# A change to a kernel

A Trainium2 kernel in raw Bass. Each change is traced through the code before it is run; then its result is given, and at the end why.

## The inputs

From the reference program:

~~~python
D_MODEL = 1024
BATCH = 1
SEQ = 256
DEPTH = 2
CHUNK = 64
N_MIXERS = 2
N_SSM_LAYERS = (DEPTH + N_MIXERS - 1) // N_MIXERS
N_ATTN_LAYERS = DEPTH // N_MIXERS
SSM_GROUP = 16
SSM_GROUPS = D_MODEL // SSM_GROUP
SSM_STATE = 64
DT_MIN = 1e-3
DT_MAX = 1e-1
DIFF_HEAD_DIM = 64
DIFF_HEADS = D_MODEL // (2 * DIFF_HEAD_DIM)
V_HEAD_DIM = 2 * DIFF_HEAD_DIM
ROPE_THETA = 10000.0
Q_BLOCK = 128
N_EXPERT_GROUPS = 4
EXPERTS_PER_GROUP = 8
TOP_K = 2
D_EXPERT = D_MODEL // 4
EPS = 1e-6
kernel_name = "hybrid_s5_diffattn_hiermoe_stream"
_drawn_inputs = setup_inputs
def setup_inputs(seed: int = 0) -> dict:
    key = jax.random.key(seed)
    ks = jax.random.split(key, 32)
    f32 = jnp.float32
    def nrm(k, shape, scale):
        return jax.random.normal(k, shape, f32) * scale
    NA, NB, L = N_SSM_LAYERS, N_ATTN_LAYERS, DEPTH
    G, P, HG = SSM_GROUPS, SSM_STATE, SSM_GROUP
    NG, NE, F = N_EXPERT_GROUPS, EXPERTS_PER_GROUP, D_EXPERT
    D = D_MODEL
    n_idx = jnp.arange(P, dtype=f32)
    return {
        'x': nrm(ks[0], (BATCH, SEQ, D), 1.0),
        'norm_mix_g': 1.0 + nrm(ks[1], (L, D), 0.02),
        'norm_ffn_g': 1.0 + nrm(ks[2], (L, D), 0.02),
        'final_norm_g': 1.0 + nrm(ks[3], (D,), 0.02),
        'ssm_w_in': nrm(ks[4], (NA, D, D), D ** -0.5),
        'ssm_lam_re': -0.5 + nrm(ks[5], (NA, G, P), 0.01),
        'ssm_lam_im': math.pi * n_idx + nrm(ks[6], (NA, G, P), 0.01),
        'ssm_log_dt': jax.random.uniform(ks[7], (NA, G), f32, math.log(DT_MIN), math.log(DT_MAX)),
        'ssm_b_re': nrm(ks[8], (NA, G, P, HG), (0.5 / HG) ** 0.5),
        'ssm_b_im': nrm(ks[9], (NA, G, P, HG), (0.5 / HG) ** 0.5),
        'ssm_c_re': nrm(ks[10], (NA, G, HG, P), (0.5 / P) ** 0.5),
        'ssm_c_im': nrm(ks[11], (NA, G, HG, P), (0.5 / P) ** 0.5),
        'ssm_d': nrm(ks[12], (NA, D), 1.0),
        'ssm_w_glu': nrm(ks[13], (NA, D, 2 * D), D ** -0.5),
        'attn_w_qkv': nrm(ks[14], (NB, D, 3 * D), D ** -0.5),
        'attn_lambda_q1': nrm(ks[15], (NB, DIFF_HEAD_DIM), 0.1),
        'attn_lambda_k1': nrm(ks[16], (NB, DIFF_HEAD_DIM), 0.1),
        'attn_lambda_q2': nrm(ks[17], (NB, DIFF_HEAD_DIM), 0.1),
        'attn_lambda_k2': nrm(ks[18], (NB, DIFF_HEAD_DIM), 0.1),
        'attn_subln_g': 1.0 + nrm(ks[19], (NB, V_HEAD_DIM), 0.02),
        'attn_w_o': nrm(ks[20], (NB, D, D), D ** -0.5),
        'moe_w_router_group': nrm(ks[21], (L, D, NG), D ** -0.5),
        'moe_b_router_group': nrm(ks[22], (L, NG), 0.01),
        'moe_w_router_expert': nrm(ks[23], (L, D, NG, NE), D ** -0.5),
        'moe_b_router_expert': nrm(ks[24], (L, NG, NE), 0.01),
        'moe_w_gate': nrm(ks[25], (L, NG, NE, D, F), D ** -0.5),
        'moe_w_up': nrm(ks[26], (L, NG, NE, D, F), D ** -0.5),
        'moe_w_down': nrm(ks[27], (L, NG, NE, F, D), F ** -0.5),
    }
def setup_inputs(seed=0):
    import zlib
    import numpy as np
    out = dict(_drawn_inputs(seed))
    spreads = {}
    factors = {'final_norm_g': 3.013, 'ssm_lam_re': 8.0, 'attn_subln_g': 3.108}
    for name, (base, spread) in spreads.items():
        noise = np.random.default_rng([zlib.crc32(name.encode()), seed]).standard_normal(out[name].shape)
        drawn = base * np.exp(spread * noise) if base else spread * noise
        out[name] = __import__('jax').numpy.asarray(drawn.astype(out[name].dtype))
    for name, factor in factors.items():
        out[name] = (out[name] * factor).astype(out[name].dtype)
    return out
~~~

## The kernel

This version passes the check below. Parts that the changes do not touch are left out, as marked.

~~~python
import math
from contextlib import ExitStack
import numpy as np
import concourse.bass as bass
from concourse import mybir
F32 = mybir.dt.float32
I32 = mybir.dt.int32
BF16 = mybir.dt.bfloat16
ALU = mybir.AluOpType
ACT = mybir.ActivationFunctionType
AX = mybir.AxisListType
P = 128
D = 1024
T = 256
TT = T // P
KD = D // P
# ... lines 17 to 22 left out
SEG = 8
# ... lines 24 to 27 left out
E = NG * NE
QE = 4
NQ = E // QE
SLOTS = 32
# ... lines 32 to 42 stand in the diff
C_BEFORE = C_ID + P
C_ONES = C_BEFORE + P // 2
C_MINUS = C_ONES + P // 2
C_SLOT = C_MINUS + P // 2
C_SKIP = C_SLOT + T + SLOTS
C_ROPE = C_SKIP + PC
C_STEP = C_ROPE + TT * 4 * 32
C_UPTO = C_STEP + NQ * 7
C_TURN = C_UPTO + 9 * 8
# ... lines 52 to 65 stand in the diff
    c = np.zeros((P, C_N), np.float32)
    i = np.arange(P)
    c[:, C_ID:C_ID + P] = np.eye(P)
    ones = np.full((P, P), 0x3F80, np.uint16)
# ... lines 70 to 78 left out
    for tt in range(TT):
        c[:, C_ROPE + 128 * tt:C_ROPE + 128 * (tt + 1)] = rope[tt]
    c[:, C_STEP:C_STEP + NQ * 7] = np.tile(SLOTS * np.arange(1, 8), NQ)
# ... lines 82 to 84 left out
def spread(ap, axis, n):
    a = ap.unsqueeze(axis)
    shape = list(a.shape)
    shape[axis] = n
    return a.to_broadcast(shape)
def build(nc, a, out):
    with ExitStack() as ctx:
# ... lines 92 to 94 left out
        def sem(name):
            return ctx.enter_context(nc.semaphore(name))
        ring = sb("ring", [P, UNITS, UNIT])
        x = sb("x", [P, TT, D])
        xr = sb("xr", [P, TT, KD, P])
        hT = sb("hT", [P, KD, T])
        gains = sb("gains", [P, 2, D])
# ... lines 102 to 104 left out
        small = sb("small", [P, 64])
        cum = [sb(f"cum{l}", [P, 17], I32) for l in range(2)]
        work = sb("work", [P, 18560])
        ps = ctx.enter_context(nc.psum_tensor("ps", [P, 8, 512], F32))
        ident = con[:, C_ID:C_ID + P]
        before = con[:, C_BEFORE:C_ONES].bitcast(BF16)
        ones = con[:, C_ONES:C_MINUS].bitcast(BF16)
        minus = con[:, C_MINUS:C_SLOT].bitcast(BF16)
        def part(off, n):
            return work[:, off:off + n]
        Fw = part(0, 4096).rearrange("p (r c) -> p r c", r=PAIRS)
        W2 = part(4096, 8192).rearrange("p (i r c) -> p i r c", i=2, r=PAIRS)
        X = part(12288, 64 * M).rearrange("p (i l r h) -> p i l r h", i=2, l=SEG, r=PAIRS)
# ... lines 118 to 134 left out
        bb1 = xr[:, 1, :, :].rearrange("p k q -> p (k q)")
# ... lines 136 to 150 left out
        t3 = xr[:, 0, 0:4, :].rearrange("p k q -> p (k q)")
        t4 = xr[:, 0, 4:8, :].rearrange("p k q -> p (k q)")
        scanP, scanQ = (hT[:, 4 * n:4 * n + 4, :].rearrange("p k t -> p (k t)") for n in range(2))
        powers_ps = ps[:, 6, 0:480].rearrange("p (i j r) -> p i j r", i=3, j=5)
        second_ps = ps[:, 7, :]
        lam_ps = ps[:, 3, 0:128].rearrange("p (n r) -> p n r", n=4)
        sig = part(2048, 1024).rearrange("p (n c) -> p n c", n=2)
# ... lines 158 to 166 stand in the diff
        sel = part(o, 128).bitcast(BF16).rearrange("p (a s) -> p a s", a=TT)
        o += 128
        scw = part(o, 256).rearrange("p (a s) -> p a s", a=TT)
# ... lines 170 to 176 left out
        o += 512
        lowest = part(o, 1024)
        o += 1024
# ... lines 180 to 185 stand in the diff
        o += 1024
        lg = part(o, 72).rearrange("p (a n) -> p a n", a=TT)
        o += 72
# ... lines 189 to 196 left out
        items = part(o, 2 * ITEMS + NQ).bitcast(I32)
        o += 2 * ITEMS + NQ
# ... lines 199 to 207 left out
        at = part(9216, 512)
# ... lines 209 to 214 left out
        Pb = xr[:].rearrange("p a k q -> p a (k q)").rearrange("p b (i n) -> p b i n", i=2)
        atT = gains[:, 0, :].rearrange("p (b n) -> p b n", b=2)
# ... lines 217 to 219 left out
        s_d = sem("d_in")
        s_con, s_x, s_lam, s_bc, s_router, s_gain0, s_gains, s_gain, s_att = (
            sem(n) for n in ("con_in", "x_in", "lam_in", "bc_in", "router_in", "gain0_in", "gains_in", "gain_in", "att_in"))
        landed = [sem(f"landed{u}") for u in range(SLOTN)]
        out_done = sem("out_done")
# ... lines 225 to 230 stand in the diff
        lam_ready, lam_psum, c_psum, c_ready = (sem(n) for n in ("lam_ready", "lam_psum", "c_psum", "c_ready"))
        cleared, half_clear, rest_clear, warm = sem("cleared"), sem("half_clear"), sem("rest_clear"), sem("warm")
        u_done, u4_ready, u4_late = sem("u_done"), sem("u4_ready"), sem("u4_late")
        w1_ready, w1_first, w2_ready, w1_turned, w1T_ready = (
            sem(n) for n in ("w1_ready", "w1_first", "w2_ready", "w1_turned", "w1T_ready"))
        part_ready = sem("part_ready")
        k_done, k_ready, f_ready, v_done = (sem(n) for n in ("k_done", "k_ready", "f_ready", "v_done"))
        v_kept_x, v_kept_late = sem("v_kept_x"), sem("v_kept_late")
        bbar_ready, block_b, pow_ready = sem("bbar_ready"), sem("block_b"), sem("pow_ready")
        state = sem("state")
        y_done, gelu_ready, g_turned, g_ready = (sem(n) for n in ("y_done", "gelu_ready", "g_turned", "g_ready"))
        glu_done, sig_ready, glu_prod = sem("glu_done"), sem("sig_ready"), sem("glu_prod")
        logits_done, gate_sub, gate_exp, mask_ready, pos_done, cum_ready = (
            sem(n) for n in ("logits_done", "gate_sub", "gate_exp", "mask_ready", "pos_done", "cum_ready"))
        sel_ready, scw_ready, gathered, xg_ready = (sem(n) for n in ("sel_ready", "scw_ready", "gathered", "xg_ready"))
        gate_done, gu_done, sil_ready, hid_ready, turned = (
# ... lines 247 to 253 stand in the diff
        scores_done, peak_ready, exp_ready, att_ready, att_turned, attT_ready, av_done = (
            sem(n) for n in ("scores_done", "peak_ready", "exp_ready", "att_ready", "att_turned", "attT_ready", "av_done"))
        osq, ovar, oroot, o_ready, o_turned, oT_ready, wo_done = (
            sem(n) for n in ("osq", "ovar", "oroot", "o_ready", "o_turned", "oT_ready", "wo_done"))
        final_ready = sem("final_ready")
        places = [ring[:, u, :] for u in range(UNITS)] + [part(10208, UNIT), part(10208 + UNIT, UNIT), part(6112, UNIT)]
# ... lines 260 to 265 stand in the diff
        def slot_of(i):
            return plan[i][0]
        def landing(i):
            slot, _, count = plan[i]
            return landed[slot], count
        def unit(l, q, j):
            return 56 * l + 6 * q + j
        total_S = [ps[:, 2 * tt:2 * tt + 2, :].rearrange("p b n -> p (b n)") for tt in range(TT)]
        MOST = 2 * MAXPASS * NQ
        def passes_of(eng, l, q):
            return (eng.value_load(cum[l][0:1, q + NQ:q + NQ + 1], min_val=0, max_val=MOST),
                    eng.value_load(cum[l][0:1, q:q + 1], min_val=1, max_val=MAXPASS))
        def passes_through(eng, l, q=NQ - 1):
            return eng.value_load(cum[l][0:1, NQ + q + 1:NQ + q + 2], min_val=1, max_val=MOST)
        def first_item(eng, l):
            return 0 if l == 0 else eng.value_load(cum[0][0:1, 2 * NQ:2 * NQ + 1], min_val=1, max_val=MOST) + 1
        def stack(copy, b, n):
# ... lines 283 to 285 left out
            return copy(dst, ups[32 * quad:32 * quad + 32, :, :, :, SB - 1 - j])
        def inputs_kept(copy, o, b):
            src = ps[:, 2 * (o % 2) + b, :].rearrange("p (r i l h) -> p i l r h", r=4, i=2, l=SEG)
# ... lines 289 to 295 left out
        def _(sp):
            for tt in range(TT):
                sp.dma_start(x[:, tt, :], a["x"][0, tt * P:(tt + 1) * P, :]).then_inc(s_x, 16)
            sp.dma_start(con[:], a["con"]).then_inc(s_con, 16)
            def columns(i, w, c0, kp):
                u = i if i < UNITS else slot_of(i)
                src = w.rearrange("(p k) n -> p k n" if kp else "(k p) n -> p k n", k=KD)
                sp.dma_start(win[u], src[:, :, c0:c0 + 512]).then_inc(landed[u], 16)
            columns(0, a["ssm_w_in"][0], 0, False)
            for i, n in enumerate(("re", "im")):
                sp.dma_start(Bn[:, i, :, :], a["ssm_b_" + n][0].rearrange("(r g) p h -> (g p) r h", g=2)).then_inc(s_bc, 16)
                sp.dma_start(Cn[:, i, :, :], a["ssm_c_" + n][0].rearrange("(c g) h p -> (g h) c p", g=8)).then_inc(s_bc, 16)
            columns(1, a["ssm_w_in"][0], 512, False)
            for i, g in ((1, a["norm_ffn_g"][0]), (2, a["norm_mix_g"][1]), (3, a["norm_ffn_g"][1])):
                sp.dma_start(gq[:, i, :], g.rearrange("(k q) -> q k" if i == 2 else "(q k) -> q k", k=KD)).then_inc(s_gains, 16)
            for l in range(2):
                sp.dma_start(wr[:, l, :, 0:NG], a["moe_w_router_group"][l].rearrange("(p k) n -> p k n", k=KD)).then_inc(s_router, 16)
                sp.dma_start(wr[:, l, :, NG:], a["moe_w_router_expert"][l].rearrange("(p k) g e -> p k (g e)", k=KD)).then_inc(s_router, 16)
                sp.dma_start(rb[:, l, 0:NG], a["moe_b_router_group"][l].partition_broadcast(P)).then_inc(s_router, 16)
                sp.dma_start(rb[:, l, NG:], a["moe_b_router_expert"][l].rearrange("g e -> (g e)").partition_broadcast(P)).then_inc(s_router, 16)
            def whole(l, q, j):
                i = unit(l, q, j)
                here, _ = landing(i)
                name = ("moe_w_gate", "moe_w_up", "moe_w_down")[j // 2]
# ... lines 320 to 328 stand in the diff
                u = GLU_AT[half][c]
                src = a["ssm_w_glu"][0].rearrange("(k p) n -> p k n", k=KD)
                c0 = 1024 * half + 512 * c
                sp.dma_start(win[u], src[:, :, c0:c0 + 512]).then_inc(landed[u], 16)
            sp.wait_ge(u_done, 4)
            glu(0, 0)
            sp.wait_ge(u_done, 8)
            glu(1, 0)
            sp.wait_ge(v_done, 8)
            glu(0, 1)
            glu(1, 1)
            sp.wait_ge(k_done, 4)
            sp.wait_ge(w2_ready, 4)
            sp.wait_ge(y_done, 4)
            whole(0, 0, 0)
            whole(0, 0, 1)
            sp.wait_ge(g_turned, 4)
            whole(0, 0, 2)
            whole(0, 0, 3)
            sp.wait_ge(glu_done, 3)
            whole(0, 0, 4)
            whole(0, 0, 5)
            sp.wait_ge(glu_done, 4)
            whole(0, 1, 0)
            whole(0, 1, 1)
            through = {}
            def freed(i):
                slot, last, _ = plan[i]
# ... lines 357 to 362 stand in the diff
                    if c < 6:
                        sp.wait_ge(qkv_done, 7 + c)
                    else:
                        sp.wait_ge(wo_done, c - 3)
                    return
                at = last if last < 6 * NQ else last - 6 * NQ - 8
                l, q, j = int(last > 6 * NQ), at // 6, at % 6
                if (l, q) not in through:
                    sp.wait_ge(cum_ready, l + 1)
                    through[l, q] = passes_through(sp, l, q)
                if j < 2:
                    sp.wait_ge(gate_done, through[l, q])
                elif j < 4:
                    sp.wait_ge(gu_done, through[l, q])
                else:
                    sp.wait_ge(down_done, through[l, q] * 2 + 1)
            for i in range(8, 6 * NQ):
                freed(i)
                whole(0, i // 6, i % 6)
            for c in range(8):
                freed(unit(0, NQ, c))
                if c < 6:
                    columns(unit(0, NQ, c), a["attn_w_qkv"][0], 512 * c, False)
                else:
                    columns(unit(0, NQ, c), a["attn_w_o"][0], 512 * (c - 6), False)
            sp.wait_ge(x_new, 2)
            sp.dma_start(gains[:, 1, :], a["final_norm_g"].partition_broadcast(P)).then_inc(s_gain, 16)
            for i in range(6 * NQ):
                freed(unit(1, 0, i))
                if i == 8:
                    sp.wait_ge(wo_done, 4)
                whole(1, i // 6, i % 6)
            for tt in range(TT):
                sp.wait_ge(final_ready, tt + 1)
                sp.dma_start(out[0, tt * P:(tt + 1) * P, :], xr[:, tt, :, :].rearrange("p k q -> p (k q)")).then_inc(out_done, 16)
            sp.wait_ge(out_done, 32)
        @block.gpsimd
        def _(pool):
# ... lines 401 to 412 left out
            pool.wait_ge(hT_psum, 1)
# ... lines 414 to 439 left out
        def _(act):
            def dma(dst, src, s):
                act.dma_start(dst, src).then_inc(s, 16)
# ... lines 443 to 449 stand in the diff
                               accum_out=small[:, 8 + tt:9 + tt]).then_inc(squares, 1)
            def keep_turned(i, banks):
                for b in range(2):
                    if i == 0:
                        act.wait_ge(hT_psum, b + 1)
                    for k in (2 * b, 2 * b + 1):
                        ins = act.activation(hT[:, k, :], ps[:, banks + b, 256 * (k % 2):256 * (k % 2) + 256], ACT.Copy,
                                             scale=gq[:, i, k:k + 1])
# ... lines 458 to 474 stand in the diff
            def root_tile(i, tt):
                act.wait_ge(var_ready, VARS[i] + tt)
                act.activation(small[:, 12 + tt:13 + tt], small[:, 10 + tt:11 + tt], ACT.Sqrt).then_inc(root_ready, 1)
            def keep_tile(i, tt):
                act.wait_ge(hT_psum, TURNED[i] + tt)
                for k in range(4):
                    ins = act.activation(hT[:, k, tt * P:(tt + 1) * P], ps[:, TURN_AT[i][tt], P * k:P * k + P], ACT.Copy,
                                         scale=gq[:, i, k:k + 1])
                ins.then_inc(hT_ready, 1)
            act.wait_ge(warm, 1)
            act.activation(small[:, 40:41], small[:, 41:42], ACT.Sqrt)
# ... lines 486 to 488 left out
            act.wait_ge(var_ready, 1)
            act.activation(small[:, 12:14], small[:, 10:12], ACT.Sqrt).then_inc(root_ready, 1)
            act.wait_ge(s_lam, 48)
# ... lines 492 to 498 stand in the diff
            act.activation(lam[:, 6, :], lam[:, 6, :], ACT.Sin).then_inc(sin_ready, 1)
            for n in range(4):
                ins = act.activation(part(8192 + 1024 * n, 1024), con[:, 0:1024], ACT.Copy, scale=0.0)
            ins.then_inc(rest_clear, 1)
            act.wait_ge(c_psum, 1)
            for i in range(2):
                act.copy(Cc[:, i, :, :].rearrange("p r c -> p (r c)"), ps[:, 4 + i, :]).then_inc(c_ready, 1)
# ... lines 506 to 511 left out
            def stack_by(b, ns):
                act.wait_ge(u_done, 2 * b + 2)
                for n in ns:
                    stack(act.copy, b, n).then_inc(u4_ready, 1)
            act.wait_ge(normed, 2)
# ... lines 517 to 519 left out
            for i in range(2):
                for g in range(2):
                    h = slice(64 * g, 64 * g + 64)
                    act.copy(BB[i][h, :, 16 * g:16 * g + 16], Bb[h, i, :, :]).then_inc(block_b, 1)
            def first(o):
# ... lines 525 to 528 left out
                for i in range(2):
                    act.copy(W1[o % 2][:, i, :, 0, :], BB[i][:, OCT * o:OCT * o + OCT, :]).then_inc(w1_first, 1)
# ... lines 531 to 537 left out
            def keep_x(o):
                for b in range(2):
                    act.wait_ge(v_done, 2 * o + b + 1)
                    inputs_kept(act.copy, o, b).then_inc(v_kept_late, 1)
            def own(half):
                act.wait_ge(k_ready, half + 1)
                if half == 0:
                    act.wait_ge(cleared, 6)
                for j in range(SB):
                    for r in range(4):
                        kps = ps[32 * r:32 * r + 32, 6 + half, :].rearrange("p (q n) -> p q n", q=KD // 2)
                        dst = Fw[32 * j:32 * j + 32, 16 * half:16 * half + 16, :].rearrange("p (q a) n -> p q a n", a=4)
                        act.copy(dst[:, :, r, 32 * (3 - j):P], kps[:, :, 0:32 * (j + 1)]).then_inc(f_ready, 1)
# ... lines 551 to 607 left out
            def moe(l):
                act.activation(small[:, 40:41], small[:, 41:42], ACT.Exp)
                banks = [(tt, b) for tt in range(TT) for b in range(2)]
                def keep_part(i, done, counter, n):
                    tt, b = banks[n]
                    act.wait_ge(done, 4 * l + n + 1)
                    act.copy(parts[i][:, tt, 4 * b:4 * b + 4, :].rearrange("p k q -> p (k q)"), ps[:, BACK[tt][b], :]).then_inc(counter, 1)
# ... lines 615 to 627 left out
                act.copy(xg[:, 4:8, :].rearrange("p k s -> p (k s)"), ps[:, 5, :]).then_inc(xg_ready, 1)
                for q in range(NQ):
                    n0, passes = passes_of(act, l, q)
                    with act.Fori(0, passes) as p:
# ... lines 632 to 636 left out
                        act.wait_ge(scat1, n + 1)
                        act.copy(turned_both, ps[:, 7, :]).then_inc(back_ready, 1)
                        act.wait_ge(gathered, 2 * n + 2 * l + 4)
                        act.copy(xg[:, 4:8, :].rearrange("p k s -> p (k s)"), ps[:, 5, :]).then_inc(xg_ready, 1)
                        act.wait_ge(down_done, 2 * n + 3)
                        act.copy(yy[:, 512:1024], ps[:, 7, :]).then_inc(y1_ready, 1)
# ... lines 643 to 650 left out
            def keep_v(tt):
                for c in range(4, 6):
                    act.wait_ge(qkv_done, 6 * tt + c + 1)
                    act.copy(vv[:, tt, 512 * c - 2048:512 * c - 1536], ps[:, c if tt == 0 else c % 2, :]).then_inc(v_kept, 1)
# ... lines 655 to 658 left out
            def soft(g):
                b, _, heads, sbank, _, _, _ = groups[g]
# ... lines 661 to 671 left out
            def keep_att(g):
# ... lines 673 to 675 left out
                act.copy(atT[:, g % 2, :], ps[:, groups[g][4], :]).then_inc(attT_ready, 1)
            def keep_o(g):
# ... lines 678 to 682 left out
                act.copy(dst, ps[:, groups[g][5], 0:512 if g < 2 else 256]).then_inc(osq, 1)
            def root_o(n):
                c0, c1 = (0, 8) if n == 0 else (8 + 2 * n - 2, 8 + 2 * n)
                act.wait_ge(ovar, n + 1)
                act.activation(oroots[:, c0:c1], ovars[:, c0:c1], ACT.Sqrt).then_inc(oroot, 1)
            def keep_oT(n):
                act.wait_ge(o_turned, n + 1)
                if n < 2:
                    dst, src = oT[:, 4 * n:4 * n + 4, 0:P], ps[:, 5 - n, :]
                else:
                    dst, src = oT[:, 2 * n - 4:2 * n - 2, P:2 * P], ps[:, 4, 0:2 * P]
                act.copy(dst, src.rearrange("p (h t) -> p h t", t=P)).then_inc(oT_ready, 1)
# ... lines 695 to 725 left out
            root_tile(3, 0)
# ... lines 727 to 732 left out
            keep_tile(3, 0)
            square_tile(1, 8)
            root_tile(3, 1)
            keep_tile(3, 1)
            total = moe(1)
            norm(4, total + 1)
        @block.vector
        def _(dve):
# ... lines 741 to 745 left out
            TTo, TS, STT, RED = dve.tensor_tensor, dve.tensor_scalar, dve.scalar_tensor_tensor, dve.tensor_reduce
            def norm(i):
                dve.wait_ge(squares, 2 * i + 2)
# ... lines 749 to 763 stand in the diff
                for b in (2, 3):
                    dve.wait_ge(hT_psum, TURNED[i] if i else b + 1)
                    TTo(hT[:, 2 * b:2 * b + 2, :], ps[:, banks + b, :].rearrange("p (k t) -> p k t", k=2),
                        spread(gq[:, i, 2 * b:2 * b + 2], 2, 256), ALU.mult).then_inc(hT_late, 1)
            def var_tile(i, tt):
                dve.wait_ge(squares, 2 * i + 1 + tt)
                TS(small[:, 10 + tt:11 + tt], small[:, 8 + tt:9 + tt], 1.0 / D, EPS, ALU.mult, ALU.add).then_inc(var_ready, 1)
            def norm_tile(i, tt):
                dve.wait_ge(root_ready, VARS[i] + tt)
                link(dve.reciprocal(small[:, 14 + tt:15 + tt], small[:, 12 + tt:13 + tt]))
                scale_tile(tt)
            def keep_tile(i, tt):
                dve.wait_ge(hT_psum, TURNED[i] + tt)
                TTo(hT[:, 4:8, tt * P:(tt + 1) * P], ps[:, TURN_AT[i][tt] + 1, :].rearrange("p (k t) -> p k t", k=4),
                    spread(gq[:, i, 4:8], 2, P), ALU.mult).then_inc(hT_late, 1)
            dve.memset(small[:, 41:42], 1.0).then_inc(warm, 1)
# ... lines 780 to 785 left out
            dve.wait_ge(squares, 2)
            TS(small[:, 10:12], small[:, 8:10], 1.0 / D, EPS, ALU.mult, ALU.add).then_inc(var_ready, 1)
            dve.wait_ge(root_ready, 1)
            link(dve.reciprocal(small[:, 14:16], small[:, 12:14]))
            dve.wait_ge(s_con, 16)
            for tt in range(TT):
                scale_tile(tt)
            dve.wait_ge(dt_ready, 1)
            dtb = spread(small[0:32, 2:4], 2, 64)
# ... lines 795 to 803 left out
            link(STT(V(1), V(0), -C1, L(3), ALU.mult, ALU.add))
            link(STT(V(1), V(0), -C2, V(1), ALU.mult, ALU.add))
            link(STT(V(1), V(0), -C3, V(1), ALU.mult, ALU.add))
            PI_IN = 3.1415925
            link(TS(L(6), V(1), PI_IN, -PI_IN, ALU.min, ALU.max))
            link(STT(V(2), L(6), -1.0, L(6), ALU.mult, ALU.max))
            link(TS(L(5), V(2), -1.0, math.pi / 2, ALU.mult, ALU.add))
            dve.sem_inc(arg_ready, 1)
# ... lines 812 to 818 stand in the diff
            link(TTo(V(1), L(4), L(5), ALU.mult))
            link(TTo(V(2), L(4), L(6), ALU.mult))
            link(TS(V(3), V(1), -1.0, None, ALU.add))
# ... lines 822 to 905 left out
            def skips(half):
                dve.wait_ge(k_done, 2 * half + 2)
                taps = ps[:, 6 + half, :].rearrange("p (q n) -> p q n", q=KD // 2)[:, :, 0:PC]
                TTo(taps, taps, skip[:, 4 * half:4 * half + 4, :], ALU.add).then_inc(k_ready, 1)
# ... lines 910 to 919 left out
            def carries(half):
                rs = slice(16 * half, 16 * half + 16)
                at = lambda h: X[:, :, 0, rs, h]
# ... lines 923 to 976 left out
            def moe(l):
# ... lines 978 to 1074 left out
                for q in range(NQ):
# ... lines 1076 to 1091 left out
                        weigh(strip1, n + 2 * l + 1)
                        dve.wait_ge(gathered, 2 * n + 2 * l + 4)
                        dve.wait_ge(scw_ready, 2 * n + 2 * l + 4)
                        select(strip2, slots2)
# ... lines 1096 to 1107 stand in the diff
            link(TTo(rope1[:, 0:128].rearrange("p (n c) -> p n c", n=2), l4[:, :, 0, :], l4[:, :, 1, :], ALU.mult))
            RED(asm[:, 0:2], rope1[:, 0:128].rearrange("p (n c) -> p n c", n=2), AX.X, ALU.add).then_inc(lam_sum, 1)
            dve.wait_ge(lam_exp, 1)
# ... lines 1111 to 1113 left out
            def rotate(tt, c):
# ... lines 1115 to 1122 left out
                src = ps[:, c if tt == 0 else c % 2, :].rearrange("p (h n) -> p h n", h=8)
                ra, rc = (v.rearrange("p (h n) -> p h n", h=8) for v in (rope1, rope2))
                TTo(ra, src, spread(cs, 1, 8), ALU.mult).then_inc(dstep, 1)
                TTo(rc[:, :, 0:32], src[:, :, 32:64], spread(sn[:, 0:32], 1, 8), ALU.mult).then_inc(dstep, 1)
                count[0] += 2
                link(TTo(rc[:, :, 32:64], src[:, :, 0:32], spread(sn[:, 32:64], 1, 8), ALU.mult))
                TTo(nat[:, c % 2, :], rope1, rope2, ALU.add).then_inc(qkv_kept, 1)
            def peak(g):
                b, _, heads, sbank, _, _, _ = groups[g]
# ... lines 1132 to 1140 left out
            def combine(g):
                b, _, heads, _, _, _, _ = groups[g]
# ... lines 1143 to 1170 left out
            def norm_o(n):
                hv, cols, _ = spread_o(n)
# ... lines 1173 to 1208 left out
            var_tile(3, 0)
            norm_o(3)
            norm_tile(3, 0)
            var_o(4)
            norm_o(4)
            keep_tile(3, 0)
            add_mix(2, 2)
            add_mix(3, 3)
            var_tile(3, 1)
            norm_tile(3, 1)
            keep_tile(3, 1)
            moe(1)
            norm(4)
        @block.tensor
        def _(pe):
# ... lines 1224 to 1242 stand in the diff
                if tt == 0:
                    pe.wait_ge(s_router, 128)
                pe.wait_ge(hT_ready, 4 * l + 3 + tt)
                pe.wait_ge(hT_late, 4 * l + 3 + tt)
                for k in range(KD):
                    ins = mm(ps[:, 5, 36 * tt:36 * tt + 36], hT[:, k, tt * P:(tt + 1) * P], wr[:, l, k, :],
                             start=(k == 0), stop=(k == KD - 1))
                if tt == TT - 1:
                    ins.then_inc(logits_done, 1)
# ... lines 1252 to 1258 stand in the diff
                if c == 6:
                    pe.wait_ge(bbar_ready, 1)
                for k in range(KD):
                    if c == 0 and k % 2 == 0:
                        pe.wait_ge(hT_ready if k < 4 else hT_late, k // 2 % 2 + 1)
                    ins = mm(ps[:, c // 2, 256 * (c % 2):256 * (c % 2) + 256], win[c // 4][:, k, P * (c % 4):P * (c % 4) + P],
                             hT[:, k, :], start=(k == 0), stop=(k == KD - 1))
                ins.then_inc(u_done, 1)
            def turn_params():
                pe.wait_ge(lam_ready, 1)
                pe.wait_ge(s_d, 16)
                for n in range(4):
                    pe.transpose(lam_ps[:, n, :], lam2[:, n + 1, :], ident[0:32, 0:32]).then_inc(lam_psum, 1)
                pe.transpose(ps[:, 3, 192:200], drep[0:8, :], ident[0:8, 0:8]).then_inc(lam_psum, 1)
                pe.wait_ge(s_bc, 64)
                idg = ident.rearrange("p (r g h) -> p r g h", g=2, h=16)
                for i in range(2):
                    for q in range(KD):
                        for g in range(2):
                            ins = mm(ps[64 * g:64 * g + 64, 4 + i, 64 * q:64 * q + 64], Cn[:, i, q, :], idg[:, :, g, :],
# ... lines 1279 to 1367 left out
            def glu(n, ks):
                tt, c = n % 2, n // 2
                for k in ks:
                    if k % 2 == 0:
                        pe.wait_ge(g_ready, k // 2 + 1)
                    for half in range(2):
                        u = GLU_AT[half][c]
                        if k == 0:
                            pe.wait_ge(landed[u], 16 * DENSE[u])
                        ins = mm(ps[:, GLU_OUT[n] + half, :], gT[:, k, tt * P:(tt + 1) * P], win[u][:, k, :],
# ... lines 1378 to 1391 left out
            turn_g(3)
            glu(0, range(4, KD))
            glu(2, range(4, KD))
# ... lines 1395 to 1401 stand in the diff
                    for k in range(4):
                        ins = mm(ps[:, BACK[tt][b], P * k:P * k + P], hT[:, 4 * b + k, tt * P:(tt + 1) * P], ident,
                                 start=(k == 0), stop=False, skip_group_check=True)
                    ins.then_inc(h_back, 1)
                def less(i, ready, done, n):
                    tt, b = banks[n]
                    pe.wait_ge(ready, 4 * l + n + 1)
                    mm(ps[:, BACK[tt][b], :], minus, parts[i][:, tt, 4 * b:4 * b + 4, :].rearrange("p k q -> p (k q)"),
                       start=False, stop=(i == 1), skip_group_check=True).then_inc(done, 1)
                for n in range(4):
                    less(0, p0_ready, r1_done, n)
                    if n < 3:
                        residual(l, n // 2, n % 2)
# ... lines 1415 to 1417 left out
                mm(ps[:, 5, 128:160], before, msk[:, 0, :], start=True, stop=True)
                mm(ps[:, 5, 160:192], before, msk[:, 1, :], start=True, stop=False)
                mm(ps[:, 5, 160:192], ones, msk[:, 0, :], start=False, stop=True)
                mm(ps[:, 5, 192:224], ones, msk[:, 0, :], start=True, stop=False)
                mm(ps[:, 5, 192:224], ones, msk[:, 1, :], start=False, stop=True).then_inc(pos_done, 1)
# ... lines 1423 to 1429 stand in the diff
                            for i in range(3):
                                ins = mm(ps[:, 4 + k // 4, P * (k % 4):P * (k % 4) + P], parts[i][:, tt, k, :], sel[:, tt, :],
                                         start=(tt == 0 and i == 0), stop=(tt == TT - 1 and i == 2))
                        if k % 4 == 3:
                            ins.then_inc(gathered, 1)
                def wait_landed(q, j):
                    for e in range(2):
                        here, count = landing(unit(l, q, j + e))
                        pe.wait_ge(here, count)
                    return [slot_of(unit(l, q, j + e)) for e in range(2)]
                def project_pair(q, j, done):
                    slots = wait_landed(q, j)
                    for k in range(KD):
                        for e in range(QE):
                            s = slice(32 * e, 32 * e + 32)
                            ins = mm(ps[s, 6 + j // 2, 0:256], xg[:, k, s], pairs[slots[e // 2]][e % 2][:, k, :],
                                     start=(k == 0), stop=(k == KD - 1))
                    ins.then_inc(done, 1)
                def turn_hid(n):
                    pe.wait_ge(scw_ready, 2 * n + 2 * l + 2)
                    pe.wait_ge(hid_ready, n + 2)
                    for tt in range(TT):
                        pe.transpose(ps[:, 7, 256 + P * tt:256 + P * tt + P], scw[:, tt, :], ident)
# ... lines 1453 to 1459 left out
                for q in range(NQ):
                    n0, passes = passes_of(pe, l, q)
                    with pe.Fori(0, passes) as p:
# ... lines 1463 to 1471 left out
                        pe.wait_ge(back_ready, n + 1)
                        for half in range(2):
                            for k in range(2):
                                for e in range(QE):
                                    s = slice(32 * e, 32 * e + 32)
                                    ins = mm(ps[s, 6 + half, :], hidT[:, P * k + 32 * e:P * k + 32 * e + 32],
                                             downs[slots[e // 2]][e % 2][:, k, 512 * half:512 * half + 512],
                                             start=(k == 0), stop=(k == 1))
                            ins.then_inc(down_done, 1)
                        for half, (y_here, scat) in enumerate(((y0_ready, scat0), (y1_ready, scat1))):
                            pe.wait_ge(y_here, n + 1)
                            for tt in range(TT):
                                ins = mm(ps[:, 2 * tt + half, :], swT[:, P * tt:P * tt + P],
                                         yy[:, 512 * half:512 * half + 512], start=False, stop=True, skip_group_check=True)
                            ins.then_inc(scat, 1)
            turn_tile(1, 0)
            glu(3, range(KD))
            logits(0, 0)
# ... lines 1490 to 1496 stand in the diff
                if tt:
                    if c in (0, 1):
                        pe.wait_ge(qkv_kept, 2)
                    elif c in (2, 3):
# ... lines 1501 to 1503 left out
                for k in range(KD):
                    ins = mm(ps[:, c if tt == 0 else c % 2, :], hT[:, k, tt * P:(tt + 1) * P], win[slot][:, k, :],
                             start=(k == 0), stop=(k == KD - 1))
                ins.then_inc(qkv_done, 1)
            def turn_qk(tt, c):
# ... lines 1509 to 1512 left out
                for h in range(4):
                    ins = pe.transpose(ps[:, (6 if tt == 0 else 2) + c % 2, P * h:P * h + P], nat[:, c % 2, P * h:P * h + P], ident)
                ins.then_inc(qk_turned, 1)
            def scores(g):
                b, h0, heads, sbank, _, _, _ = groups[g]
# ... lines 1518 to 1534 left out
            def values(g):
                b, h0, heads, _, _, obank, col = groups[g]
# ... lines 1537 to 1542 left out
                for h in range(heads):
                    for k in range(b + 1):
                        n = (b + 1) * h + k
                        ins = mm(ps[:, obank, col + P * h:col + P * h + P], atT[:, g % 2, P * n:P * n + P],
                                 vv[:, k, P * (h0 + h):P * (h0 + h) + P], start=(k == 0), stop=(k == b))
                ins.then_inc(av_done, 1)
            def turn_o(n):
                pe.wait_ge(o_ready, max(n, 1))
                src = osb[0][:, 512 * n:512 * n + 512] if n < 2 else osb[1][:, 256 * (n - 2):256 * (n - 2) + 256]
                for h in range(src.shape[1] // P):
                    ins = pe.transpose(ps[:, 5 if n == 0 else 4, P * h:P * h + P], src[:, P * h:P * h + P], ident)
                ins.then_inc(o_turned, 1)
            def out_proj(c, bank):
                slot = slot_of(unit(0, NQ, 6 + c))
                pe.wait_ge(*landing(unit(0, NQ, 6 + c)))
                pe.wait_ge(oT_ready, 2)
                for k in range(KD):
                    ins = mm(ps[:, bank, :], oT[:, k, 0:P], win[slot][:, k, :], start=(k == 0), stop=(k == KD - 1))
                ins.then_inc(wo_done, 1)
            def out_add(g):
# ... lines 1563 to 1565 left out
                for c in range(2):
                    for k in (h0, h0 + 1):
                        ins = mm(ps[:, 2 + c, :], oT[:, k, P:2 * P], win[slot_of(unit(0, NQ, 6 + c))][:, k, :],
# ... lines 1569 to 1583 stand in the diff
            pe.wait_ge(v_kept, 2)
            scores(0)
            project(1, 0)
# ... lines 1587 to 1645 left out
~~~

## The check

Each version is built for the chip and then run in the instruction-level simulator with its race detector on. The run must end, and the outputs must be finite and agree with the reference within bounds. A version can fail by a data race, a semaphore race, a deadlock, NaN or inf, wrong values, a read of memory that it has not written, or a refusal by the build. The simulator fills memory that was never written with NaN and refuses most reads of bytes that still belong to an earlier tile.

## Change 1, to the kernel above

~~~diff
--- before.py
+++ after.py
@@ -32,11 +32,12 @@
 MAXPASS = T // SLOTS
 UNIT = 4096
 UNITS = 6
-SLOTN = 10
+SLOTN = 11
 TURNS = (4, 5, 6, 7, 0, 1, 3, 2)
 LATE = 8
 SPLIT = 9
-DENSE = (2, 2, 1, 1, 0, 0, 0, 0, 0, 0)
+SPLIT1 = 10
+DENSE = (2, 2, 1, 1, 0, 0, 0, 0, 0, 0, 0)
 ITEMS = 32
 NO = -1.0e30
 C_ID = 0
@@ -52,14 +53,16 @@
 C_N = C_TURN + 1
 def slot_plan():
     dense = range(6 * NQ, 6 * NQ + 16)
-    order, used, plan = [(s, None) for s in TURNS] + [(LATE, None), (SPLIT, None)], list(DENSE), []
+    order, used, plan = [(s, None) for s in TURNS] + [(LATE, None), (SPLIT, None), (SPLIT1, None)], list(DENSE), []
     for i in range(2 * 6 * NQ + 8):
-        at = next(n for n, (s, _) in enumerate(order) if not (s == LATE and i in dense) and not (s == SPLIT and i >= 6 * NQ))
+        at = next(n for n, (s, _) in enumerate(order) if not (s == LATE and i in dense) and not (s == SPLIT and i >= 6 * NQ) and not (s == SPLIT1 and i <= 6 * NQ + 16))
         if i == 6 * NQ + 16:
             at = next(n for n, (s, _) in enumerate(order) if s == LATE)
+        if i == 6 * NQ + 17:
+            at = next(n for n, (s, _) in enumerate(order) if s == SPLIT1)
         slot, last = order.pop(at)
         used[slot] += 1
-        plan.append((slot, last, (32 if slot == SPLIT else 16) * used[slot]))
+        plan.append((slot, last, (32 if slot in (SPLIT, SPLIT1) else 16) * used[slot]))
         order.append((slot, i))
     return plan
 def constants():
@@ -158,9 +161,9 @@
         GLU_AT = ((0, 3), (1, 2))
         GLU_OUT = (4, 6, 0, 2)
         GLU_ORDER = (0, 2, 1, 3)
-        TURN_AT = {1: (4, 6), 3: (0, 6)}
-        VARS = (1, 2, 4, 5, 7)
-        TURNED = (4, 5, 7, 8)
+        TURN_AT = {1: (4, 6), 2: (6, 4), 3: (0, 6)}
+        VARS = (1, 2, 4, 6, 8)
+        TURNED = (4, 5, 7, 9)
         o = 0
         xg = part(o, 1024).rearrange("p (k s) -> p k s", k=KD)
         o += 1024
@@ -180,6 +183,7 @@
         parts = [v.bitcast(BF16).rearrange("p (a k q) -> p a k q", a=TT, k=KD)
                  for v in (xr[:, 0, :, :].rearrange("p k q -> p (k q)"), xr[:, 1, :, :].rearrange("p k q -> p (k q)"), lowest)]
         scales = part(3072, 2 * P).rearrange("p (a n) -> p a n", a=TT)
+        grow = part(18432, P)
         gq = part(18400, 4 * KD).rearrange("p (i k) -> p i k", i=4)
         BACK = ((4, 3), (6, 7))
         yy = part(o, 1024)
@@ -225,6 +229,7 @@
         dstep, pstep = sem("dve_steps"), sem("pool_steps")
         squares, var_ready, root_ready, normed = (sem(n) for n in ("squares", "var_ready", "root_ready", "normed"))
         hT_psum, hT_ready, hT_late = sem("hT_psum"), sem("hT_ready"), sem("hT_late")
+        g_psum, g_kept = sem("g_psum"), sem("g_kept")
         h_back, p0_ready, p1_ready, r1_done, r2_done = (sem(n) for n in ("h_back", "p0_ready", "p1_ready", "r1_done", "r2_done"))
         mixed = sem("mixed")
         dt_ready, er_ready, arg_ready, sin_ready = (sem(n) for n in ("dt_ready", "er_ready", "arg_ready", "sin_ready"))
@@ -247,7 +252,7 @@
             sem(n) for n in ("gate_done", "gu_done", "sil_ready", "hid_ready", "turned"))
         down_done, y0_ready, y1_ready, scat0, scat1 = (
             sem(n) for n in ("down_done", "y0_ready", "y1_ready", "scat0", "scat1"))
-        back_ready, x_new = sem("back_ready"), sem("x_new")
+        back_ready, x_new, x_free = sem("back_ready"), sem("x_new"), sem("x_free")
         qkv_done, qkv_kept, v_kept, qk_turned, qkT_ready = (
             sem(n) for n in ("qkv_done", "qkv_kept", "v_kept", "qk_turned", "qkT_ready"))
         lam_sum, lam_exp = sem("lam_sum"), sem("lam_exp")
@@ -260,6 +265,7 @@
         win = [v.rearrange("p (k n) -> p k n", k=KD) for v in places]
         halves = [(v[:, 0:UNIT // 2], v[:, UNIT // 2:UNIT]) for v in places]
         halves.append((gains[:].rearrange("p a n -> p (a n)"), hT[:].rearrange("p k t -> p (k t)")))
+        halves.append((x[:].rearrange("p a n -> p (a n)"), hT[:].rearrange("p k t -> p (k t)")))
         pairs = [[v.rearrange("p (k f) -> p k f", k=KD) for v in both] for both in halves]
         downs = [[v.rearrange("p (k n) -> p k n", k=2) for v in both] for both in halves]
         plan = slot_plan()
@@ -320,9 +326,9 @@
                 w = a[name][l].rearrange("g e r c -> (g e) (r c)")
                 e0 = QE * q + 2 * (j % 2)
                 src = w[e0:e0 + 2, :].rearrange("e (p n) -> p e n", p=P)
-                if slot_of(i) == SPLIT:
+                if slot_of(i) in (SPLIT, SPLIT1):
                     for e in range(2):
-                        sp.dma_start(halves[SPLIT][e], src[:, e, :]).then_inc(here, 16)
+                        sp.dma_start(halves[slot_of(i)][e], src[:, e, :]).then_inc(here, 16)
                 else:
                     sp.dma_start(places[slot_of(i)].rearrange("p (e n) -> p e n", e=2), src).then_inc(here, 16)
             def glu(half, c):
@@ -357,6 +363,8 @@
                 if last is None:
                     if slot == SPLIT:
                         sp.wait_ge(h_back, 4)
+                    if slot == SPLIT1:
+                        sp.wait_ge(x_free, 2)
                     return
                 if 6 * NQ <= last < 6 * NQ + 8:
                     c = last - 6 * NQ
@@ -443,7 +451,7 @@
             dma(lam[:, 0, :], a["ssm_lam_re"][0].rearrange("(r g) p -> r (g p)", g=2), s_lam)
             dma(lam[:, 1, :], a["ssm_lam_im"][0].rearrange("(r g) p -> r (g p)", g=2), s_lam)
             dma(small[0:32, 0:2], a["ssm_log_dt"][0].rearrange("(r g) -> r g", g=2), s_lam)
-            dma(gq[:, 0, :], a["norm_mix_g"][0].rearrange("(k q) -> q k", k=KD), s_gain0)
+            dma(grow[0:8, :], a["norm_mix_g"][0].rearrange("(k q) -> k q", k=KD), s_gain0)
             dma(drep[0:8, :], a["ssm_d"][0].rearrange("(c p) -> c p", p=P), s_d)
             def square(tt, src):
                 act.activation(xr[:, tt, :, :].rearrange("p k q -> p (k q)"), src, ACT.Square,
@@ -458,17 +466,17 @@
                     ins.then_inc(hT_ready, 1)
             def norm(i, first):
                 act.activation(small[:, 40:41], con[:, C_TURN:C_TURN + 1], ACT.Sqrt)
+                act.wait_ge(scat1, first)
                 for tt in range(TT):
-                    if tt == 0:
-                        act.wait_ge(scat1, first)
-                    elif i == 2:
-                        act.wait_ge(x_new, 1)
                     square(tt, total_S[tt])
-                act.wait_ge(var_ready, VARS[i])
-                act.activation(small[:, 12:14], small[:, 10:12], ACT.Sqrt).then_inc(root_ready, 1)
-                if i < 4:
-                    act.wait_ge(hT_psum, TURNED[i])
-                    keep_turned(i, 4)
+                    if i == 2:
+                        root_tile(2, tt)
+                if i == 2:
+                    keep_tile(2, 0)
+                    keep_tile(2, 1)
+                else:
+                    act.wait_ge(var_ready, VARS[i])
+                    act.activation(small[:, 12:14], small[:, 10:12], ACT.Sqrt).then_inc(root_ready, 1)
             def square_tile(tt, added):
                 act.wait_ge(mixed, added)
                 square(tt, x[:, tt, :])
@@ -492,7 +500,9 @@
             act.activation(small[0:32, 2:4], small[0:32, 0:2], ACT.Exp).then_inc(dt_ready, 1)
             act.wait_ge(er_ready, 1)
             act.activation(lam[:, 4, :], lam[:, 2, :], ACT.Exp).then_inc(sin_ready, 1)
-            act.wait_ge(s_gain0, 16)
+            act.wait_ge(g_psum, 1)
+            act.copy(gq[:, 0, :], ps[:, 7, 0:KD]).then_inc(g_kept, 1)
+            act.wait_ge(g_kept, 1)
             keep_turned(0, 0)
             act.wait_ge(arg_ready, 1)
             act.activation(lam[:, 5, :], lam[:, 5, :], ACT.Sin).then_inc(sin_ready, 1)
@@ -749,15 +759,10 @@
                 TS(small[:, 10:12], small[:, 8:10], 1.0 / D, EPS, ALU.mult, ALU.add).then_inc(var_ready, 1)
                 dve.wait_ge(root_ready, VARS[i])
                 link(dve.reciprocal(small[:, 14:16], small[:, 12:14]))
-                if i == 2:
-                    for tt in range(TT):
-                        scale_tile(tt)
-                    keep_turned(2, 4)
-                else:
-                    dve.wait_ge(s_gain, 16)
-                    for tt in range(TT):
-                        STT(xr[:, tt, :, :].rearrange("p k q -> p (k q)"), total_S[tt], small[:, 14 + tt:15 + tt],
-                            gains[:, 1, :], ALU.mult, ALU.mult).then_inc(final_ready, 1)
+                dve.wait_ge(s_gain, 16)
+                for tt in range(TT):
+                    STT(xr[:, tt, :, :].rearrange("p k q -> p (k q)"), total_S[tt], small[:, 14 + tt:15 + tt],
+                        gains[:, 1, :], ALU.mult, ALU.mult).then_inc(final_ready, 1)
             def scale_tile(tt):
                 TS(scales[:, tt, :], ident, small[:, 14 + tt:15 + tt], None, ALU.mult).then_inc(normed, 1)
             def keep_turned(i, banks):
@@ -812,7 +817,7 @@
             link(TTo(V(0), L(0), L(0), ALU.mult))
             link(TTo(V(1), L(1), L(1), ALU.mult))
             link(TTo(V(0), V(0), V(1), ALU.add))
-            dve.wait_ge(s_gain0, 16)
+            dve.wait_ge(g_kept, 1)
             keep_turned(0, 0)
             link(dve.reciprocal(V(0), V(0)))
             dve.wait_ge(sin_ready, 3)
@@ -1096,12 +1101,14 @@
                 if l == 0:
                     total = passes_through(dve, 0)
                     dve.wait_ge(scat1, total + 1)
-                    dve.tensor_copy(x[:, 1, :], total_S[1]).then_inc(x_new, 1)
-                    dve.wait_ge(squares, 5)
-                    dve.tensor_copy(x[:, 0, :], total_S[0]).then_inc(x_new, 1)
-                    dve.wait_ge(x_new, 2)
+                    for tt in range(TT):
+                        dve.tensor_copy(x[:, tt, :], total_S[tt]).then_inc(x_new, 1)
+                        var_tile(2, tt)
+                        dve.wait_ge(x_new, tt + 1)
+                        norm_tile(2, tt)
+                    keep_tile(2, 0)
+                    keep_tile(2, 1)
             moe(0)
-            norm(2)
             lambda_init = 0.8 - 0.6 * math.exp(-0.3)
             dve.wait_ge(s_att, 80)
             l4 = lam4.rearrange("p (n i) c -> p n i c", i=2)
@@ -1224,19 +1231,18 @@
             mm = pe.matmul
             def by_k(tt):
                 return x[:, tt, :].rearrange("p (q k) -> p k q", k=KD)
-            def turn(i):
-                pe.wait_ge(normed, 2 * i + 2)
+            def turn():
+                pe.wait_ge(normed, 2)
                 for b in range(4):
                     for k in (2 * b, 2 * b + 1):
                         for tt in range(TT):
-                            ins = mm(ps[:, (4 if i else 0) + b, 256 * (k % 2) + P * tt:256 * (k % 2) + P * tt + P], x[:, tt, P * k:P * k + P],
+                            ins = mm(ps[:, b, 256 * (k % 2) + P * tt:256 * (k % 2) + P * tt + P], x[:, tt, P * k:P * k + P],
                                      scales[:, tt, :], start=True, stop=True)
-                    if i == 0 or b == 3:
-                        ins.then_inc(hT_psum, 1)
+                    ins.then_inc(hT_psum, 1)
             def turn_tile(i, tt):
                 pe.wait_ge(normed, 2 * i + 1 + tt)
                 for k in range(KD):
-                    ins = mm(ps[:, TURN_AT[i][tt] + k // 4, P * (k % 4):P * (k % 4) + P], by_k(tt)[:, k, :], scales[:, tt, :],
+                    ins = mm(ps[:, TURN_AT[i][tt] + k // 4, P * (k % 4):P * (k % 4) + P], x[:, tt, P * k:P * k + P] if i == 2 else by_k(tt)[:, k, :], scales[:, tt, :],
                              start=True, stop=True)
                 ins.then_inc(hT_psum, 1)
             def logits(l, tt):
@@ -1252,7 +1258,9 @@
             for first in (turned, down_done, scat0, scat1):
                 pe.sem_inc(first, 1)
             pe.wait_ge(s_con, 16)
-            turn(0)
+            pe.wait_ge(s_gain0, 16)
+            pe.transpose(ps[:, 7, 0:KD], grow[0:KD, :], ident[0:KD, 0:KD]).then_inc(g_psum, 1)
+            turn()
             def inputs(c):
                 if c % 4 == 0:
                     pe.wait_ge(landed[c // 4], 16)
@@ -1395,7 +1403,7 @@
             glu(1, range(4, KD))
             def residual(l, tt, half):
                 pe.wait_ge(mixed, 4 * l + 2 + 2 * tt)
-                mm(ps[:, 2 * tt + half, :], ident, x[:, tt, 512 * half:512 * half + 512], start=True, stop=True)
+                return mm(ps[:, 2 * tt + half, :], ident, x[:, tt, 512 * half:512 * half + 512], start=True, stop=True)
             def moe(l):
                 banks = [(tt, b) for tt in range(TT) for b in range(2)]
                 for tt, b in banks:
@@ -1423,7 +1431,7 @@
                 less(1, p1_ready, r2_done, 2)
                 less(1, p1_ready, r2_done, 3)
                 pe.wait_ge(part_ready, 4 * l + 2)
-                residual(l, 1, 1)
+                residual(l, 1, 1).then_inc(x_free, 1)
                 def gather(ks):
                     for k in ks:
                         for tt in range(TT):
@@ -1490,7 +1498,6 @@
             turn_tile(1, 1)
             logits(0, 1)
             moe(0)
-            turn(2)
             def project(tt, c):
                 slot = slot_of(unit(0, NQ, c))
                 pe.wait_ge(*landing(unit(0, NQ, c)))
@@ -1569,15 +1576,19 @@
                                  start=(k == 0), stop=(k == KD - 1))
                     if g == 5:
                         ins.then_inc(wo_done, 1)
-            pe.wait_ge(hT_ready, 6)
-            pe.wait_ge(hT_late, 6)
+            turn_tile(2, 0)
+            pe.wait_ge(hT_ready, 5)
+            pe.wait_ge(hT_late, 5)
             project(0, 0)
+            turn_tile(2, 1)
             project(0, 1)
             turn_qk(0, 0)
             project(0, 2)
             turn_qk(0, 1)
             project(0, 3)
             turn_qk(0, 2)
+            pe.wait_ge(hT_ready, 6)
+            pe.wait_ge(hT_late, 6)
             project(0, 4)
             turn_qk(0, 3)
             project(0, 5)
~~~

### Trace

1. The hunks in order.
- SLOTN 11, SPLIT1 = 10, DENSE longer: one more `landed` semaphore.
- `slot_plan`: SPLIT1 is barred for i <= 64, forced at i = 65, and counts 32 per use.
- TURN_AT gains 2: (6, 4); VARS (1,2,4,6,8); TURNED (4,5,7,9).
- `grow = part(18432, P)`; semaphores g_psum, g_kept, x_free.
- halves[10] = (x, hT).
- `whole` splits for SPLIT1; `freed` waits x_free >= 2.
- The gain-0 DMA goes to `grow[0:8, :]`.
- ACT `norm`: per-tile square and root, `keep_tile(2, ·)`; the x_new wait is removed.
- ACT copies `ps[:, 7, 0:KD]` into gq.
- DVE `norm` loses its i == 2 branch; DVE waits g_kept; DVE `moe` tail is per tile.
- PE: `turn()`, `turn_tile` for i == 2, a transpose into bank 7, `residual` increments x_free, `turn(2)` is removed, the projection prologue changes.

2. Space and operands. `grow` covers work 18432..18559, and work holds 18560, so it fits. gq covers 18400..18431 and does not overlap it. The transpose takes [8,128] fp32 to [128,8] in PSUM, and element (q,k) is g[128k+q], the layout the old DMA gave. Its input is written by the DMA and waited on with `pe.wait_ge(s_gain0, 16)`. ACT reads after g_psum, and both gq readers wait g_kept. Later writers of bank 7 are in lines left out.

3. Counters for norm 2.
- var_ready: 1 after norm 0, 3 after norm 1. `var_tile(2, ·)` gives 4 and 5, matching VARS[2] + tt. Norm 3 gives 6 and 7, norm 4 gives 8. root_ready follows the same count.
- hT_psum: 4, then 5 and 6, then 7 and 8 (TURNED[2] = 7), then 9 and 10 (TURNED[3] = 9).
- normed: 5 and 6, matching `2 * i + 1 + tt`.
- hT_ready and hT_late: two increments each, as before, so 5 and 6. `logits(1, tt)` still waits 7 and 8.
No count is unreachable, so these give no deadlock.

4. The end of moe(0) on the two PSUM readers. `total_S[tt]` is `ps[:, 2 * tt:2 * tt + 2, :]`, so tile 0 is banks 0 and 1, tile 1 is banks 2 and 3, all 128 partitions. The old code read:
- ACT: wait scat1, `square(0, total_S[0])`, wait x_new >= 1, `square(1, total_S[1])`.
- DVE: wait scat1, copy `total_S[1]`, x_new = 1, `dve.wait_ge(squares, 5)`, copy `total_S[0]`.
So ACT held banks 0-1 while DVE held banks 2-3, and each swap was guarded. The removed block takes two waits with it: ACT's `act.wait_ge(x_new, 1)` and DVE's `dve.wait_ge(squares, 5)` ahead of the copy.

5. Do the two engines now read the same banks together? Trip tt = 0:
- ACT: `act.wait_ge(scat1, first)`, then `square(0, total_S[0])`, reading banks 0-1.
- DVE: `dve.wait_ge(scat1, total + 1)`, then `dve.tensor_copy(x[:, 0, :], total_S[0])`, reading banks 0-1.
The call `norm(4, total + 1)` shows ACT's `first` is of the same form; the call for i = 2 is in lines left out, but the body of ACT's `norm` and DVE's tail are printed whole. The only wait in front of either read is scat1. DVE's wait on squares >= 5 now sits in `var_tile(2, 0)`, after the copy. x_new = 1 is waited on by DVE itself, and no longer by ACT. Neither read is ordered against the other, and both are released by the same PE increment. The Trainium skill, "PSUM — Partial Sum Buffer", states that two different engines on one bank and quadrant at once raise a collision error, a ScalarE read against a VectorE read included, and that colliding readers mostly get wrong data. This is a PSUM bank conflict at the first trip.

6. Trip tt = 1. ACT runs `root_tile(2, 0)` (increments root_ready to 4), then `square(1, total_S[1])` on banks 2-3. DVE waits root_ready >= 4, runs the reciprocal and `scale_tile(0)`, then copies `total_S[1]`. The wait orders DVE after the square root, not after ACT's next instruction. ACT's next wait that involves DVE is var_ready >= 5, after the square. Banks 2-3 are therefore read by both without order as well, a second instance of the same fault.

7. PE inputs after the norm. `turn_tile(2, 0)` waits normed >= 5, which follows `dve.wait_ge(x_new, 1)`, so x tile 0 is complete. It writes banks 6-7; ACT and DVE read 6 and 7 separately after hT_psum >= 7. `project(0, 0)` writes bank 0 after hT_ready >= 5 and hT_late >= 5, which follow `square(0)` through the squares, var_ready and hT_psum chain and the copy through x_new. `turn_tile(2, 1)` waits normed >= 6, which follows squares >= 6 and x_new >= 2, so banks 2 and 3 are free for `project(0, 2)` and `project(0, 3)`. Banks 4-5 are rewritten by `project(0, 4)` and `project(0, 5)` only after the waits for 6. `turn_qk(0, 0)` writes bank 6 after its reader incremented hT_ready to 5. These close on the quoted waits.

8. The new slot. i = 65 is `unit(1, 1, 3)`: 56 + 6 + 3. SP reaches it at loop index 9 and waits x_free >= 2, the second `residual(l, 1, 1)`, in moe(1). That matmul depends on units up to 55 only, so no cycle forms. The Trainium skill, "TensorE: Matmul & The Clock Gate", states that matmuls start and end in program order, so earlier PE reads of x (residuals, `turn_tile(3, ·)`) and of hT (logits, h_back matmuls) are complete. ACT's `square_tile` reads and the `keep_tile` writes precede those matmuls through normed, hT_ready and hT_late. The hT view is 2048 wide, as is x. In layer 1 the final norm reads `total_S`, not x. Reuse of slot 10 goes through `freed` with last >= 65, where `at = last - 56` is valid. SPLIT holds hT only for i < 48, so the two never share it. Other readers of x or hT inside moe are in lines left out.

9. x_free has one incrementer and one waiter, at value 2, reached only by the second increment. `sp.wait_ge(x_new, 2)` is still met by the two copies. No semaphore race shows.

10. Weighing. The build has space and legal operands, and the counts balance. The unordered ScalarE and VectorE reads of banks 0-1 in step 5 lack an ordering edge on every schedule and come at the end of moe(0), before the repeat in step 6 and before the slot-10 traffic. The forecast is a data race by PSUM bank conflict between `square(0, total_S[0])` and `dve.tensor_copy(x[:, 0, :], total_S[0])`.

Verdict before the run: it fails with a data race (chance of passing: 14 in 100).

### Result

The version failed with a data race.

~~~text
PsumBankConflict: PSUM bank conflict (core 0): Activation READ(ps) and the earlier DVE READ(ps) both use PSUM bank 0, partitions 0-31, and nothing orders them: the earlier instruction is DVE instruction #448 and engine Activation is only synchronized with DVE instructions through #443.
Prior Instruction I-3711 : DVE TensorCopy wait:S[scat1]>=R[DVE_tmp_3708] out=[dt.float32@x_set:[[2048, 128], [1, 1024]]] in=[dt.float32@ps_set:[[4096, 128], [1, 1024]]]  update:S[x_new]++1
Current Instruction I-1261 : ACT Activation wait:S[scat1]>=R[Activation_tmp_1258] out=[dt.float32@xr_set:[[2048, 128], [1, 1024]], dt.float32@small_set+8:[[64, 128], [1, 1]]] in=[dt.float32@ps_set:[[4096, 128], [1, 1024]], 0, 1, 0] func=ActivationFunctionType.Square  update:S[squares]++1
~~~

## Trying a fix

Steps 5 and 6 found this fault. Activation's READ from `square` and DVE #448, the TensorCopy incrementing `x_new`, meet on bank 0; Activation knows DVE only through #443. Putting `var_tile(2, tt)` first restores the squares wait before both copies, keeping the per-tile scheme.

~~~diff
--- before.py
+++ after.py
@@ -1103,6 +1103,6 @@
                     dve.wait_ge(scat1, total + 1)
                     for tt in range(TT):
+                        var_tile(2, tt)
                         dve.tensor_copy(x[:, tt, :], total_S[tt]).then_inc(x_new, 1)
-                        var_tile(2, tt)
                         dve.wait_ge(x_new, tt + 1)
                         norm_tile(2, tt)
~~~

The copies now follow squares >= 5 and squares >= 6, so each pair of banks passes from ACT to DVE. ACT's second square needs only `var_ready` 4, issued before the first copy, so no cycle forms and every count stays. The risk is a fault that the stop hid: the new slot over `x` and `hT` in layer 1, whose readers partly lie in left-out lines. The printed waits make passing likely. Chance of passing: 84 in 100.

The patched version passed the check.

The pass confirms that no unordered pair is left in the simulated run; the patched version was not run on a chip. The patch cures the fault, on banks 2 and 3 too. With it the copy of `total_S[0]` may still run during `square(1, total_S[1])`. The old overlap, of copying `total_S[1]` during `square(0, total_S[0])`, was given up by change 1 itself: there `norm_tile(2, 0)` stands before that copy and waits for `root_ready` >= 4, which follows `squares` >= 5. "restores the squares wait before both copies" is inexact: before the change only the copy of `total_S[0]` had it. No run tested the slot-10 hunks alone.

## Why change 1 failed

The deciding rule is in the message and in the Trainium skill, "PSUM — Partial Sum Buffer": two engines must not use one bank and quadrant at once, even if both only read. Before the change, `dve.wait_ge(squares, 5)` protected banks 0 and 1, and `act.wait_ge(x_new, 1)` protected banks 2 and 3. A chip would be harmed when the reads overlap: a collision error, and mostly wrong data for the readers.

The trace in hindsight. Step 5 decided it, and step 4 listed the two lost waits. The message settles the doubt in step 5 about the left-out call for i = 2: the square waits on `scat1` alone. Step 6's second conflict was not reached by the failing run; the patched version closes it with `var_tile(2, 1)`, whose wait for `squares` >= 6 precedes the copy of `total_S[1]`. Steps 2 and 8 left open what stands in left-out lines (later writers of bank 7, other readers of `x` and `hT` inside `moe`); step 7 rests on the printed waits, with `turn_qk(0, 0)` behind `pe.wait_ge(hT_ready, 5)` in the order of TensorE's code. The patched version keeps those parts unchanged, and the check found no fault there.

To carry over. When a change reorders a section where two engines use PSUM, for reading or writing, list each engine's banks and quadrants trip by trip and find the wait, direct or through a chain, between the two accesses of each bank and quadrant; a shared wait on the producer does not order two readers.
